# A change to a kernel

A Trainium2 kernel in Tile. Each change is traced through the code before it is run; then its result is given, and at the end why.

## The inputs

From the reference program:

~~~python
D_MODEL = 1024
BATCH = 1
SEQ = 512
DEPTH = 2
DEC_BATCH = 8
DEC_SEQ = 4
PAST_LEN = 512
PAGE_SIZE = 128
N_MIXERS = 2
N_ATTN_LAYERS = (DEPTH + 1) // 2
N_RET_LAYERS = DEPTH // 2
ATT_HEADS = 8
ATT_KV_HEADS = 2
ATT_HEAD_DIM = D_MODEL // ATT_HEADS
ATT_GROUP = ATT_HEADS // ATT_KV_HEADS
IDX_HEADS = 4
IDX_DIM = 64
TOPK_MAX = 256
Q_BLOCK = 128
ATT_SPLITS = (ATT_HEADS * ATT_HEAD_DIM, ATT_KV_HEADS * ATT_HEAD_DIM, ATT_KV_HEADS * ATT_HEAD_DIM,
              IDX_HEADS * IDX_DIM, IDX_DIM, IDX_HEADS)
ATT_IN_DIM = sum(ATT_SPLITS)
NUM_BUCKETS = 32
MAX_DISTANCE = 128
RET_HEADS = D_MODEL // 256
RET_KEY_DIM = D_MODEL // RET_HEADS
RET_VAL_DIM = 2 * RET_KEY_DIM
RET_CHUNK = 128
RET_IN_DIM = 2 * RET_HEADS * RET_KEY_DIM + 2 * RET_HEADS * RET_VAL_DIM
D_FF = 4 * D_MODEL
EPS = 1e-6
kernel_name = "dsa_retention_hybrid_step"
F32 = jnp.float32
_drawn_inputs = setup_inputs
def setup_inputs(seed: int = 0) -> dict:
    key = jax.random.key(seed)
    ks = jax.random.split(key, 20)
    n_pages = PAST_LEN // PAGE_SIZE
    n_used = DEC_BATCH * n_pages
    n_phys = n_used + n_used // 4
    nrm = lambda kk, shape, s: jax.random.normal(kk, shape, F32) * s
    page_table = jax.random.permutation(ks[0], n_phys)[:n_used].reshape(DEC_BATCH, n_pages).astype(jnp.int32)
    return {
        "x_prompt": nrm(ks[1], (BATCH, SEQ, D_MODEL), 1.0),
        "x_sample": nrm(ks[2], (DEC_BATCH, DEC_SEQ, D_MODEL), 1.0),
        "cache_k": nrm(ks[3], (N_ATTN_LAYERS, n_phys, PAGE_SIZE, ATT_KV_HEADS, ATT_HEAD_DIM), 1.0),
        "cache_v": nrm(ks[4], (N_ATTN_LAYERS, n_phys, PAGE_SIZE, ATT_KV_HEADS, ATT_HEAD_DIM), 1.0),
        "cache_kidx": nrm(ks[5], (N_ATTN_LAYERS, n_phys, PAGE_SIZE, IDX_DIM), 1.0),
        "state_ret": nrm(ks[6], (N_RET_LAYERS, DEC_BATCH, RET_HEADS, RET_KEY_DIM, RET_VAL_DIM), 0.1),
        "page_table": page_table,
        "rel_bias": nrm(ks[7], (NUM_BUCKETS, ATT_HEADS), 0.3),
        "ln_mix": 1.0 + nrm(ks[8], (DEPTH, D_MODEL), 0.01),
        "ln_mlp": 1.0 + nrm(ks[9], (DEPTH, D_MODEL), 0.01),
        "att_w_in": nrm(ks[10], (N_ATTN_LAYERS, D_MODEL, ATT_IN_DIM), D_MODEL ** -0.5),
        "att_q_gain": 1.0 + nrm(ks[11], (N_ATTN_LAYERS, ATT_HEAD_DIM), 0.01),
        "att_k_gain": 1.0 + nrm(ks[12], (N_ATTN_LAYERS, ATT_HEAD_DIM), 0.01),
        "att_w_out": nrm(ks[13], (N_ATTN_LAYERS, ATT_HEADS * ATT_HEAD_DIM, D_MODEL), (ATT_HEADS * ATT_HEAD_DIM) ** -0.5),
        "ret_w_in": nrm(ks[14], (N_RET_LAYERS, D_MODEL, RET_IN_DIM), D_MODEL ** -0.5),
        "ret_w_out": nrm(ks[15], (N_RET_LAYERS, RET_HEADS * RET_VAL_DIM, D_MODEL), (RET_HEADS * RET_VAL_DIM) ** -0.5),
        "mlp_w_in": nrm(ks[16], (DEPTH, D_MODEL, D_FF), D_MODEL ** -0.5),
        "mlp_w_out": nrm(ks[17], (DEPTH, D_FF, D_MODEL), D_FF ** -0.5),
    }
def setup_inputs(seed=0):
    import zlib
    import numpy as np
    out = dict(_drawn_inputs(seed))
    spreads = {}
    factors = {'ln_mlp': 4.383, 'att_q_gain': 8.0, 'att_k_gain': 6.089}
    for name, (base, spread) in spreads.items():
        noise = np.random.default_rng([zlib.crc32(name.encode()), seed]).standard_normal(out[name].shape)
        drawn = base * np.exp(spread * noise) if base else spread * noise
        out[name] = __import__('jax').numpy.asarray(drawn.astype(out[name].dtype))
    for name, factor in factors.items():
        out[name] = (out[name] * factor).astype(out[name].dtype)
    return out
~~~

## The kernel

This version passes the check below. Parts that the changes do not touch are left out, as marked.

~~~python
import math
from contextlib import ExitStack
import numpy as np
import concourse.bass as bass
import concourse.tile as tile
from concourse import mybir
from concourse._compat import with_exitstack
from concourse.masks import make_identity
import concourse._compat as _compat
def _warn_once_fixed(msg, *args, **kwargs):
    kwargs.pop("level", None)
_compat.warn_once_per_call_stack = _warn_once_fixed
# ... lines 13 to 18 left out
FT = mybir.dt.float32
FR = mybir.dt.float32r
BF = mybir.dt.bfloat16
I32 = mybir.dt.int32
AF = mybir.ActivationFunctionType
OP = mybir.AluOpType
D = 1024
KT = 8
SP = 512
NB = 8
TS = 4
NS = NB * TS
T = SP + NS
HALF = T // 2
TP = 640
# ... lines 34 to 36 left out
EPS = 1e-6
NEG = -1e30
CAUSAL = -3.0e38
# ... lines 40 to 46 left out
RH = 4
NBK = 643
BLK_OFF = (0, 128, 384, 768)
# ... lines 50 to 59 left out
def shape_constants():
# ... lines 61 to 65 left out
    lg = np.log1p(-np.exp2(-5.0 - np.arange(RH)))
# ... lines 67 to 103 left out
    strip = np.where(d[None] >= 0, np.exp(lg[:, None, None] * np.maximum(d, 0)[None]) / 16, 0.0)
# ... lines 105 to 117 left out
def decoder_step(ctx, tc, x_prompt, x_sample, cache_k, cache_v, cache_kidx, state_ret, page_table,
                 rel_bias, ln_mix, ln_mlp, att_w_in, att_q_gain, att_k_gain, att_w_out, ret_w_in,
                 ret_w_out, mlp_w_in, mlp_w_out, c_all, c_rot, c_ret, c_bkt,
                 y_prompt, y_sample, k_prompt, v_prompt, kidx_prompt, ret_prompt,
                 k_sample, v_sample, kidx_sample, ret_sample):
    nc = tc.nc
# ... lines 124 to 130 stand in the diff
    PS = {}
    def open_psum(st, name, mm, a, b):
        pool = st.enter_context(tc.tile_pool(name=name, bufs=1, space=bass.MemoryType.PSUM))
        PS.update(pool=pool, mm=mm, a=a, b=b)
    def ps_mm():
        return PS["pool"].tile([128, 2, 512], FT, name="mm", tag="mm", bufs=PS["mm"])
    def ps_a():
        return PS["pool"].tile([128, 512], FT, name="pa", tag="pa", bufs=PS["a"])
    def ps_b():
        return PS["pool"].tile([128, 512], FT, name="pb", tag="pb", bufs=PS["b"])
    def raw_tile():
        return wp.tile([128, 2048], FT, name="raw", tag="raw", bufs=3)
    def hs_tile(dt=FR):
        return hsp.tile([128, T], dt, name="hs", tag="hs")
    def xs_tile(dt=FR):
        return xsp.tile([128, T], dt, name="xs", tag="xs")
    def halves(ps, rows=slice(0, 128)):
        return ps[rows, :, :HALF]
# ... lines 149 to 155 stand in the diff
                amount -= next(gens[0])
            except StopIteration:
                gens.pop(0)
        return min(amount, 0.0) if gens else 0.0
    def tick():
        for g in list(follow):
            try:
# ... lines 163 to 170 stand in the diff
                try:
# ... lines 172 to 192 stand in the diff
    A.dma_start(grow[32:33, :], att_q_gain)
    A.dma_start(grow[33:34, :], att_k_gain)
    ident = base.tile([128, 128], FT, name="ident")
    make_identity(nc, ident)
    ones = base.tile([128, 128], FT, name="ones")
    G.memset(ones, 1.0)
    xT = [base.tile([128, T], FT, name=f"x{k}") for k in range(KT)]
# ... lines 200 to 202 left out
    sqp = base.tile([128, TP], FT, name="sqp")
    G.memset(sqp, 0.0)
    gains = base.tile([128, 34], FT, name="gains")
    RB = base.tile([128, T], FT, name="RB")
    v1 = base.tile([128, 8], FT, name="v1")
    ca = base.tile([128, NCA], FT, name="ca")
    ptab = base.tile([1, NB * NPG], I32, name="ptab")
    def cst(name, rows=128):
# ... lines 211 to 224 stand in the diff
            V.scalar_tensor_tensor(out[:, :n], b[:, :n], 1.5, y, op0=OP.add, op1=OP.mult)
            y = out[:, :n]
        return out
    def token_sums(src):
        ps = ps_b()
        for b in range(5):
            PE.matmul(ps[:, b:b + 1], src[:, 128 * b:128 * (b + 1)], ones[:, 0:1], start=True, stop=True)
        return ps
    def diagonals(r):
        dg = tmp.tile([128, 4, 128], FT, name="dg", bufs=1)
        ds = tmp.tile([NS, NS], FT, name="ds")
        for b in range(4):
            V.tensor_scalar(dg[:, b, :], ident, r[:, b:b + 1], None, op0=OP.mult)
        V.tensor_scalar(ds, ident[:NS, :NS], r[:NS, 4:5], None, op0=OP.mult)
        return dg, ds
    def spread(dgs):
        dg, ds = dgs
        pa, pb = ps_a(), ps_b()
        PE.matmul(pa, ones, dg.rearrange("p b n -> p (b n)"), start=True, stop=True)
# ... lines 244 to 252 stand in the diff
        A.activation(RB[:, :512], a, AF.Copy)
        V.tensor_copy(RB[:, 512:], b)
        if then:
            then()
    def take_x(k, gi):
        xh, xl = XS[k] = (xs_tile(), xs_tile())
        g = gains[:, gi * 8 + k:gi * 8 + k + 1]
        A.activation(xh, xT[k], AF.Identity, scale=g)
        V.scalar_tensor_tensor(xl, xT[k], g, xh.bitcast(FT), op0=OP.mult, op1=OP.subtract)
        sq = tmp.tile([128, T], FT, name="sq")
        A.activation(sq, xT[k], AF.Square)
        if k == 0:
            G.tensor_copy(acc[:, :T], sq)
# ... lines 266 to 274 left out
        eng.tensor_tensor(l, view, h.bitcast(FT), op=OP.subtract)
        return h, l
    def block(src, k0, nk, c0, cols, xs, evac, m=128, eng=None):
# ... lines 278 to 286 left out
        units = []
        for u in range(cols // (m * per)):
            units.append(dict(load=view, split=lambda u=u: split_w(view()[:, :, m * per * u:m * per * (u + 1)], eng or V),
                              first=per * u, tiles=per, m=m, xs=xs, evac=evac))
        return units
    def run(units):
        hl = None
        for i, u in enumerate(units):
            if hl is None:
                hl = u["split"]()
            nxt = units[i + 1]["split"]() if i + 1 < len(units) else None
            if i + 2 < len(units):
                units[i + 2]["load"]()
            m = u["m"]
            for t in range(u["tiles"]):
                xs = u["xs"]() if callable(u["xs"]) else u["xs"]
                ps = ps_mm()
                n = len(xs)
                for k in range(n):
                    xh, xl = xs[k]
                    for w, xx in ((hl[0], (xh, xl)), (hl[1], (xh,))):
                        for x in xx:
                            for c in range(2):
                                PE.matmul(ps[:m, c, :HALF], w[:, k, m * t:m * (t + 1)], x[:, HALF * c:HALF * (c + 1)],
                                          start=(k == 0 and w is hl[0] and x is xh),
                                          stop=(k == n - 1 and w is hl[1]))
                    if k % 2:
                        if k == n - 1:
                            g = u["evac"](u["first"] + t, ps)
                            if g is not None:
                                next(g)
                                follow.append(g)
                        tick()
            hl = nxt
    def dense8(src, c0, cols, evac, m=128, eng=None):
        return block(src, 0, 8, c0, cols, XS, evac, m, eng)
    def dense4(src, k0, xs, evac, eng=None):
        return block(src, k0, 4, 0, 512, xs, evac, eng=eng) + \
            block(src, k0, 4, 512, 512, xs, lambda m, ps: evac(m + 4, ps), eng=eng)
    def add_to_x(done=None):
        def evac(m, ps):
            V.tensor_tensor(two(xT[m]), halves(ps), two(xT[m]), op=OP.add)
            if done:
                return done(m)
# ... lines 331 to 333 left out
        V.tensor_tensor(dst_l, src, dst_h.bitcast(FT), op=OP.subtract)
    with ExitStack() as st:
        ap = st.enter_context(tc.tile_pool(name="att", bufs=1))
        open_psum(st, "att_ps", 2, 2, 2)
        w_in = att_w_in[0]
        pg = ps_a()
        PE.transpose(pg[:, :34], grow, ident[:34, :34])
        V.tensor_copy(gains, pg[:, :34])
# ... lines 342 to 350 stand in the diff
        SY.dma_start(ca, c_all)
        SY.dma_start(ptab, page_table.rearrange("b n -> (b n)").rearrange("(o n) -> o n", o=1))
        follow.append(finish_norm())
        brow_d = dram.tile([HEADS, 128, NBK], FT, name="brow_d")
        def make_bias():
            rb = ap.tile([32, HEADS], FT, name="rb")
            SY.dma_start(rb, rel_bias)
            for c, (lo, hi) in enumerate(((0, 512), (512, NBK))):
                n = hi - lo
                oh = raw_tile()[:32, :1024].rearrange("p (a n) -> p a n", a=2)
                SY.dma_start(oh[:, :, :n], c_bkt[:, :, lo:hi])
                yield 0.1
                pbk = ps_a()
                PE.matmul(pbk[:8, :n], rb, oh[:, 0, :n], start=True, stop=True)
                brow = ap.tile([8, 512], FT, name="brow", tag="KT", bufs=6)
                V.tensor_tensor(brow[:, :n], pbk[:8, :n], oh[:8, 1, :n], op=OP.add)
                SY.dma_start(brow_d[:, :, lo:hi], brow[:, None, :n].to_broadcast([HEADS, 128, n]))
                yield 0.5
        qiT = [hs_tile(FT) for _ in range(2)]
# ... lines 370 to 376 stand in the diff
            G.memset(t, 0.0)
        def ev_qi(i, ps):
            V.tensor_tensor(two(qiT[i]), halves(ps), two(RB), op=OP.mult)
            for s in range(2):
                hi = 2 * i + s
                G.tensor_copy(qis[i][64 * s:64 * s + 64, :, :, 4 * hi:4 * hi + 4],
                              qiT[i][64 * s:64 * s + 64, SP:].rearrange("p (g j t) -> p g j t", g=2, j=4))
        def ev_kw(i, ps):
            V.tensor_tensor(two(kw), halves(ps, slice(0, 68)), two(RB[:68]), op=OP.mult)
            yield
            for c, (lo, hi) in enumerate(((0, 512), (512, T))):
                ps = ps_a()
                PE.matmul(ps[:, :hi - lo], cst("seldup", 68), kw[:, lo:hi], start=True, stop=True)
                A.activation(kiT[:, lo:hi], ps[:, :hi - lo], AF.Copy)
            ps = ps_b()
            for b in range(5):
                n = 128 if b < 4 else NS
                PE.transpose(ps[:n, 68 * b:68 * (b + 1)], kw[:, 128 * b:128 * b + n], ident[:68, :68])
            A.activation(kitok[:, :4, :], ps[:, :272].rearrange("p (b d) -> p b d", b=4), AF.Copy)
# ... lines 396 to 402 stand in the diff
            for hi in range(4):
                r0 = 64 * (hi % 2)
                ps = ps_a()
                PE.matmul(ps[:, :W], qiT[hi // 2][r0:r0 + 64, 128 * blk:128 * (blk + 1)],
                          kiT[r0:r0 + 64, :W], start=True, stop=True)
                rl = hs_tile(FT)[:, :W]
                A.activation(rl, ps[:, :W], AF.Relu)
                wi = kitok[:, blk, 64 + hi:65 + hi]
                if hi == 0:
                    V.tensor_scalar(sc, rl, wi, None, op0=OP.mult)
                else:
                    V.scalar_tensor_tensor(sc, rl, wi, sc, op0=OP.mult, op1=OP.add)
# ... lines 415 to 423 stand in the diff
                V.match_replace(out=sc, in_to_replace=m8, in_values=sc, imm_value=TAKEN)
                yield W / 480
            o = BLK_OFF[blk] - 128
            V.tensor_scalar(nmask[:, o:o + W], sc, PRESENT, NEG, op0=OP.is_gt, op1=OP.mult)
# ... lines 428 to 432 left out
        nsel = ap.tile([NS, T], BF, name="nsel")
        el = ap.tile([NS, 2, 128], BF, name="el")
        def load_kidx():
            kid["t"] = raw_tile().rearrange("p (b n d) -> p b n d", b=NB, n=NPG)
            for j in range(NB * NPG):
                r = SY.value_load(ptab[0:1, j:j + 1], min_val=0, max_val=cache_k.shape[1] - 1)
# ... lines 439 to 444 stand in the diff
                PE.matmul(ps[:, :4], ei[:, gr, :], kitok[:NS, 4, 64:68], start=True, stop=True)
                wj = tmp.tile([128, 4], FT, name="wj")
                wc = tmp.tile([128, 1], FT, name="wc")
# ... lines 448 to 483 left out
            V.tensor_copy(ss[:, :HALF], pscore[:NS, 0, :HALF])
            V.tensor_copy(ss[:, HALF:SP], pscore[:NS, 1, :SP - HALF])
# ... lines 486 to 494 stand in the diff
                yield 1.3
            V.max(out=s8, in_=ss[:, :T])
            V.memset(s8[:, TOPK_S % 8:], DUMMY)
            V.match_replace(out=ss, in_to_replace=s8, in_values=ss, imm_value=TAKEN)
# ... lines 499 to 505 stand in the diff
            A.activation(two(z), halves(ps), AF.Copy)
# ... lines 507 to 541 stand in the diff
        gq = ap.tile([128, 1], FT, name="gq")
        V.tensor_scalar(gq, gains[:, 32:33], 128.0 ** -0.5, None, op0=OP.mult)
        Qs = []
        for g in range(KVH):
            t = ap.tile([128, 2, 4, HEADS, TS], FT, name=f"Qs{g}")
# ... lines 547 to 567 stand in the diff
                                    op=OP.add)
            def softmax(h):
                s = H[h]
                mx = tmp.tile([128, 4], FT, name="mx")
                sm = tmp.tile([128, 4], FT, name="sm")
                for blk in range(4):
# ... lines 574 to 581 stand in the diff
                for blk in range(4):
                    A.activation(s["P"][blk], s["P"][blk], AF.Exp, bias=mx[:, blk:blk + 1], scale=1.0,
                                 accum_out=sm[:, blk:blk + 1])
                V.reciprocal(sm, sm)
                for blk in range(4):
                    G.tensor_scalar(s["P"][blk], s["P"][blk], sm[:, blk:blk + 1], 1.0, op0=OP.mult, op1=OP.mult)
            def values(h):
                s = H[h]
                PT = []
                for j in range(4):
                    n = 128 * (4 - j)
                    ps = ps_b()
                    for blk in range(j, 4):
                        PE.transpose(ps[:, 128 * (blk - j):128 * (blk - j + 1)],
                                     s["P"][blk][:, 128 * j:128 * (j + 1)], ident)
                    t = ap.tile([128, n], FT, name=f"PT{j}", tag="KT", bufs=6)
                    if j % 2:
                        V.tensor_copy(t, ps[:, :n])
                    else:
                        A.activation(t, ps[:, :n], AF.Copy)
                    PT.append(t)
                    yield 0.06 * (4 - j)
                po = ps_a()
                for j in range(4):
# ... lines 606 to 623 stand in the diff
                for h in range(HEADS):
                    SY.dma_start(bs[32 * j + 4 * h:32 * j + 4 * h + 4, :],
                                 bass.AP(tensor=brow_d.tensor, offset=brow_d.offset + h * 128 * NBK + 3,
                                         ap=[[NBK - 1, 4], [1, 516]]))
        def gather(cache, b0):
            t = raw_tile().rearrange("p (b n d) -> p b n d", b=2, n=NPG)
            for i in range(2 * NPG):
                SY.dma_start(t[:, i // NPG, i % NPG, :],
                             cache[0][bass.ds(pages[NPG * b0 + i], 1)].rearrange("o s g d -> (o s) (g d)"))
            return t
# ... lines 634 to 640 stand in the diff
            nb = tmp.tile([128, NS], FT, name="nb")
            V.tensor_tensor(nb.rearrange("p (b t) -> p b t", b=NB),
                            bs[:, None, SP:SP + TS].to_broadcast([128, NB, TS]),
                            cst("newmask").rearrange("p (g b t) -> p g b t", g=2, b=NB)[:, gr], op=OP.add)
            V.scalar_tensor_tensor(Ps[:, :HALF], pm[:, 0, :HALF], NEG, bs[:, :HALF], op0=OP.mult, op1=OP.add)
            V.scalar_tensor_tensor(Ps[:, HALF:SP], pm[:, 1, :SP - HALF], NEG, bs[:, HALF:SP], op0=OP.mult, op1=OP.add)
            V.scalar_tensor_tensor(Ps[:, SP:], pm[:, 1, SP - HALF:HALF], NEG, nb, op0=OP.mult, op1=OP.add)
            yield 0.4
            pl = ps_mm()
            for g in range(KVH):
                kts = []
                for j in range(4):
# ... lines 653 to 659 stand in the diff
                        A.activation(t, ps, AF.Copy)
                    kts.append(t)
                    yield 0.3
                for c, (lo, hi) in enumerate(((0, HALF), (HALF, SP))):
# ... lines 664 to 678 left out
            V.tensor_scalar(Ps, Ps, sm, None, op0=OP.mult)
            Vc = [gather(cache_v, 4 * gr), gather(cache_v, 4 * gr + 2)]
            for _ in range(4):
                yield 1.0
            pt, pn = ps_b(), ps_b()
# ... lines 684 to 690 stand in the diff
            yield 1.0
            po = ps_b()
            for n in range(NPG):
                for j in range(4):
                    PE.matmul(po[32 * j:32 * (j + 1), :256], PTs[:, 128 * n + 32 * j:128 * n + 32 * (j + 1)],
# ... lines 696 to 702 left out
            for g in range(KVH):
                PE.transpose(pt[:, 128 * g:128 * (g + 1)], ot[:, 128 * g:128 * (g + 1)], ident)
# ... lines 705 to 707 left out
                              [:, :, 4 * g:4 * g + 4, :])
            yield 0.2
# ... lines 710 to 736 stand in the diff
    def mlp(l, done):
        with ExitStack() as st:
            mp = st.enter_context(tc.tile_pool(name=f"mlp{l}", bufs=2))
            open_psum(st, f"mlp_ps{l}", 3, 1, 1)
            follow.append(finish_norm())
            H = {}
            def up(c):
                H[c] = []
                def ev(i, ps):
                    r = mp.tile([128, T], FT, name="r")
                    V.scalar_tensor_tensor(two(r), halves(ps), 0.0, two(RB), op0=OP.max, op1=OP.mult)
                    A.activation(r, r, AF.Square)
                    hh, hl = hs_tile(), hs_tile()
# ... lines 750 to 753 left out
            units = up(0)
# ... lines 755 to 761 left out
    with ExitStack() as st:
        rp = st.enter_context(tc.tile_pool(name="ret", bufs=1))
        open_psum(st, "ret_ps", 2, 2, 2)
        w_in = ret_w_in[0]
        rot = rp.tile([128, 2, T], FT, name="rot")
        SY.dma_start(rot, c_rot)
        def scale_rot():
            for i in range(2):
                V.tensor_tensor(rot[:, i, :], rot[:, i, :], RB, op=OP.mult)
        follow.append(finish_norm(scale_rot))
        gam4 = [float(np.exp(np.log1p(-np.exp2(-5.0 - h)) * 4.0)) for h in range(RH)]
        qarr = []
        atsr = []
        for i in range(2):
            t = rp.tile([128, 2, 2, 4, 32], FT, name=f"qarr{i}")
            G.memset(t, 0.0)
            qarr.append(t)
            t = rp.tile([NS, 4, 32], FT, name=f"atsr{i}")
            G.memset(t, 0.0)
            atsr.append(t)
        ST = {}
        def rotated(c0, name, s, key, after):
            def ev(i, ps):
                cos, sin = two(rot[:, 0, :]), two(rot[:, 1, :])
                if i == 0:
                    out = s[key] = [rp.tile([128, T], FT, name=f"{name}{j}", bufs=1) for j in range(2)]
                    V.tensor_tensor(two(out[0]), halves(ps), cos, op=OP.mult)
                    V.tensor_tensor(two(out[1]), halves(ps), sin, op=OP.mult)
                    yield
                else:
                    out = s[key]
                    b_ = rp.tile([128, T], FT, name="rotb", tag="tz", bufs=3)
                    V.tensor_tensor(two(b_), halves(ps), sin, op=OP.mult)
                    G.tensor_tensor(out[0], out[0], b_, op=OP.subtract)
                    c_ = rp.tile([128, T], FT, name="rotc", tag="tz", bufs=3)
                    V.tensor_tensor(two(c_), halves(ps), cos, op=OP.mult)
                    G.tensor_tensor(out[1], out[1], c_, op=OP.add)
                    yield
                    yield
                    yield
                    yield from after()
            return dense8(w_in, c0, 256, ev)
        def project(h):
            s = ST[h] = {"v": [], "vf": None, "g": []}
            def after_k():
                kr = s["k"]
# ... lines 808 to 831 left out
            def after_q():
# ... lines 833 to 840 left out
            def ev_v(e, ps):
                if e == 0:
                    s["v"] += [rp.tile([128, 512], FT, name="vtk", bufs=6) for _ in range(4)]
                    s["vf"] = rp.tile([128, 512], FT, name="vf", bufs=1)
                vt, vf = s["v"], s["vf"]
                z = rp.tile([128, T], FT, name="vz", tag="tz", bufs=3)
                V.tensor_tensor(two(z), halves(ps), two(RB), op=OP.mult)
                vr = rp.tile([128, 4, NS], FT, name="vrep")
                G.tensor_copy(vr, z[:, None, SP:].to_broadcast([128, 4, NS]))
                yield
                pa = ps_a()
                for j in range(4):
                    PE.transpose(pa[:, 128 * j:128 * (j + 1)], z[:, 128 * j:128 * (j + 1)], ident)
                for j in range(4):
                    (A.copy if j % 2 else V.tensor_copy)(vt[j][:, 128 * e:128 * (e + 1)], pa[:, 128 * j:128 * (j + 1)])
                pb = ps_b()
                PE.transpose(pb[:, :128], vr.rearrange("p r n -> p (r n)"), ident)
                A.activation(vf[:, 128 * e:128 * (e + 1)], pb[:, :128], AF.Copy)
                if e == 3:
                    vst = s["vst"] = rp.tile([128, 512], FR, name="vst", bufs=1)
                    A.activation(vst, vf, AF.Copy)
                    for r in (1, 3):
                        V.tensor_tensor(vst[32 * r:32 * (r + 1), :], vf[32 * r:32 * (r + 1), :],
                                        vst[32 * r:32 * (r + 1), :].bitcast(FT), op=OP.subtract)
            def strip_load():
# ... lines 866 to 875 stand in the diff
                V.tensor_tensor(two(u), halves(ps), two(RB), op=OP.mult)
                g = hs_tile(FT)
                A.activation(g, u, AF.Sigmoid)
                G.tensor_tensor(g, g, u, op=OP.mult)
                ST[h]["g"].append(g)
            units = []
# ... lines 882 to 884 left out
        def core(h):
            s = ST[h]
            kr, qr, vt, vf, strip = s["k"], s["q"], s["v"], s["vf"], s["strip"]
# ... lines 888 to 976 left out
            for dt in range(2):
# ... lines 978 to 984 left out
                if dt == 0:
                    sums = token_sums(sqp)
                    vv = tmp.tile([128, 8], FT, name="vv")
# ... lines 988 to 994 left out
            for e in range(4):
                g = s["g"][e]
                V.tensor_tensor(g, g, ro, op=OP.mult)
                oh_, ol_ = hs_tile(), hs_tile()
                split_into(oh_, ol_, g)
                s["o"].append((oh_, ol_))
            yield 1.0
        def wout(h):
# ... lines 1003 to 1010 stand in the diff
            side.clear()
        run(project(0))
        settle()
        for h in range(RH):
            during(gate(h) + (wout(h - 1) if h else []) + (project(h + 1) if h + 1 < RH else []), [core(h)], 0.85)
        run(wout(RH - 1))
        settle()
    yo = ctx.enter_context(tc.tile_pool(name="yo", bufs=2))
    def emit(m):
        yield
        pa, pb = ps_a(), ps_b()
# ... lines 1022 to 1038 left out
def kernel(**inputs):
# ... lines 1040 to 1045 left out
    for name in _INS + _CONSTS:
        a = np.ascontiguousarray(given[name])
        arrays[f"in_{name}_dram"] = a
        args.append(nc.dram_tensor(f"in_{name}_dram", a.shape, mybir.dt.from_np(a.dtype), kind="ExternalInput").ap())
    for i, (shape, dtype) in enumerate(_OUTS):
        dt = mybir.dt.from_np(np.dtype(dtype))
        args.append(nc.dram_tensor(f"out_{i}_dram", shape, dt, kind="ExternalOutput").ap())
# ... lines 1053 to 1056 left out
~~~

## The check

Each version is built for the chip and then run in the instruction-level simulator with its race detector on. The run must end, and the outputs must be finite and agree with the reference within bounds. A version can fail by a data race, a semaphore race, a deadlock, NaN or inf, wrong values, a read of memory that it has not written, or a refusal by the build. The simulator fills memory that was never written with NaN and refuses most reads of bytes that still belong to an earlier tile. Tile gives a tile its slot at its first write; tiles of one tag take their slots in the order in which the code first writes them, while other ready work may be reordered; a deadlock over slots is found when the kernel is built.

## Change 1, to the kernel above

~~~diff
--- before.py
+++ after.py
@@ -124,7 +124,7 @@
     V, A, G, PE, SY = nc.vector, nc.scalar, nc.gpsimd, nc.tensor, nc.sync
     base = ctx.enter_context(tc.tile_pool(name="base", bufs=1))
     wp = ctx.enter_context(tc.tile_pool(name="wp", bufs=2))
-    hsp = ctx.enter_context(tc.tile_pool(name="hsp", bufs=17))
+    hsp = ctx.enter_context(tc.tile_pool(name="hsp", bufs=16))
     xsp = ctx.enter_context(tc.tile_pool(name="xsp", bufs=16))
     tmp = ctx.enter_context(tc.tile_pool(name="tmp", bufs=2))
     dram = ctx.enter_context(tc.tile_pool(name="dram", bufs=1, space=bass.MemoryType.DRAM))
@@ -149,7 +149,6 @@
     def two(ap):
         return ap.rearrange("p (c n) -> p c n", c=2)
     follow, side = [], []
-    credit = [0.0, 0.0]
     def advance(gens, amount):
         while gens and amount > 0:
             try:
@@ -163,8 +162,8 @@
                 next(g)
             except StopIteration:
                 follow.remove(g)
-        for i, (gens, rate) in enumerate(side):
-            credit[i] = advance(gens, credit[i] + rate)
+        for s in side:
+            s[2] = advance(s[0], s[2] + s[1])
     def settle():
         while follow:
             for g in list(follow):
@@ -172,21 +171,24 @@
                     next(g)
                 except StopIteration:
                     follow.remove(g)
-    def drain(*lists):
-        live = [list(g) for g in lists]
+    def drain(first, *others):
+        live = [first, *others]
         spent = [0.0] * len(live)
-        while any(live):
+        while first:
             i = min((n for n in range(len(live)) if live[n]), key=lambda n: spent[n])
             try:
                 spent[i] += next(live[i][0])
             except StopIteration:
                 live[i].pop(0)
-    xin = [raw_tile() for _ in range(2)]
-    for i in range(4):
-        (SY if i % 2 == 0 else A).dma_start(xin[i // 2][:, 1024 * (i % 2):1024 * (i % 2 + 1)],
-                                            x_prompt[0, 128 * i:128 * (i + 1), :])
-    xin_s = raw_tile()
-    SY.dma_start(xin_s[:NS, :D], x_sample.rearrange("b t d -> (b t) d"))
+    xin, xin_s = [], []
+    for c in range(4):
+        xin.append([hs_tile(FT)[:, :512].rearrange("p (b d) -> p b d", b=2) for _ in range(2)])
+        for i in range(2):
+            (A if i else SY).dma_start(xin[c][i], x_prompt[0, 256 * i:256 * (i + 1), 256 * c:256 * (c + 1)]
+                                       .rearrange("(b p) d -> p b d", p=128))
+        if c % 2 == 0:
+            xin_s.append(hs_tile(FT)[:NS, :512])
+            SY.dma_start(xin_s[-1], x_sample[:, :, 256 * c:256 * (c + 2)].rearrange("b t d -> (b t) d"))
     grow = base.tile([34, 128], FT, name="grow")
     A.dma_start(grow[0:16, :], ln_mix.rearrange("l (k p) -> (l k) p", p=128))
     A.dma_start(grow[16:32, :], ln_mlp.rearrange("l (k p) -> (l k) p", p=128))
@@ -211,14 +213,14 @@
         lo, hi = _CA[name]
         return ca[:rows, lo:hi]
     def rsqrt(x, n):
-        h = tmp.tile([128, 8], I32, name="rsh")
+        h = tmp.tile([128, 20], I32, name="rsh")
         V.tensor_scalar(h[:, :n], x.bitcast(I32), 1, None, op0=OP.logical_shift_right)
-        yi = tmp.tile([128, 8], I32, name="rsi")
+        yi = tmp.tile([128, 20], I32, name="rsi")
         V.tensor_scalar(yi[:, :n], h[:, :n], -1.0, 1597463007.0, op0=OP.mult, op1=OP.add)
         y = yi[:, :n].bitcast(FT)
-        a = tmp.tile([128, 8], FT, name="rsa")
-        b = tmp.tile([128, 8], FT, name="rsb")
-        out = tmp.tile([128, 8], FT, name="rso")
+        a = tmp.tile([128, 20], FT, name="rsa")
+        b = tmp.tile([128, 20], FT, name="rsb")
+        out = tmp.tile([128, 20], FT, name="rso")
         for _ in range(3):
             V.tensor_tensor(a[:, :n], y, y, op=OP.mult)
             V.scalar_tensor_tensor(b[:, :n], a[:, :n], -0.5, x, op0=OP.mult, op1=OP.mult)
@@ -244,9 +246,11 @@
         PE.matmul(pb[:, :NS], ones[:NS, :], ds, start=True, stop=True)
         return pa, pb[:, :NS]
     def finish_norm(then=None):
+        yield
         ps = token_sums(acc)
         V.tensor_scalar(v1[:, :5], ps[:, :5], 1.0 / D, EPS, op0=OP.mult, op1=OP.add)
         dgs = diagonals(rsqrt(v1[:, :5], 5))
+        yield
         yield
         yield
         a, b = spread(dgs)
@@ -342,9 +346,9 @@
         for k in range(KT):
             ps = ps_mm()
             for b in range(4):
-                src = xin[b // 2].rearrange("p (b d) -> p b d", b=2)[:, b % 2, 128 * k:128 * (k + 1)]
+                src = xin[k // 2][b // 2][:, b % 2, 128 * (k % 2):128 * (k % 2 + 1)]
                 PE.transpose(ps[:, 0, 128 * b:128 * (b + 1)], src, ident)
-            PE.transpose(ps[:, 1, :NS], xin_s[:NS, 128 * k:128 * (k + 1)], ident[:NS, :NS])
+            PE.transpose(ps[:, 1, :NS], xin_s[k // 4][:, 128 * (k % 4):128 * (k % 4 + 1)], ident[:NS, :NS])
             V.tensor_copy(xT[k][:, :SP], ps[:, 0, :])
             V.tensor_copy(xT[k][:, SP:], ps[:, 1, :NS])
             take_x(k, 0)
@@ -370,7 +374,7 @@
         kw = hs_tile(FT)[:68]
         kiT = hs_tile(FT)
         kitok = ap.tile([128, 5, 68], FT, name="kitok")
-        SC = {}
+        SC, ready = {}, set()
         nmask = ap.tile([128, 1152], BF, name="nmask")
         qis = [ap.tile([128, 2, 4, 32], FT, name=f"qis{it}") for it in range(2)]
         for t in qis:
@@ -396,7 +400,8 @@
             A.activation(kitok[:NS, 4, :], ps[:NS, 272:340], AF.Copy)
             SY.dma_start(kidx_prompt[0, 0].rearrange("(b p) d -> p b d", p=128), kitok[:, :4, :64])
             SY.dma_start(kidx_sample[0].rearrange("b t d -> (b t) d"), kitok[:NS, 4, :64])
-            side.append((deferred, 1.0))
+            side.append([deferred, 1.0, 0.0])
+            side.append([picks, 1.0, 0.0])
         def scores(blk):
             W = 128 * (blk + 1)
             sc = SC[blk] = ap.tile([128, 512], FT, name="sc", tag="KT", bufs=6)[:, :W]
@@ -415,9 +420,12 @@
                 yield W / 600
             G.affine_select(sc[:, W - 128:], sc[:, W - 128:], pattern=[[-1, 128]], compare_op=OP.is_ge,
                             fill=CAUSAL, base=0, channel_multiplier=1)
+            ready.add(blk)
         m8 = ap.tile([128, 8], FT, name="m8")
         def select(blk):
             W = 128 * (blk + 1)
+            while blk not in ready:
+                yield 0.5
             sc = SC[blk]
             for _ in range(TOPK // 8):
                 V.max(out=m8, in_=sc)
@@ -439,6 +447,8 @@
                 pages.append(r)
                 SY.dma_start(kid["t"][:, j // NPG, j % NPG, :],
                              cache_kidx[0][bass.ds(r, 1)].rearrange("o s d -> (o s) d"))
+                if j % 4 == 3:
+                    yield 0.5
         def sample_scores():
             for gr in range(2):
                 ps = ps_b()
@@ -486,9 +496,12 @@
             V.tensor_tensor(ss[:, SP:T], pscore[:NS, 1, SP - HALF:HALF], cst("s01", NS), op=OP.mult)
             V.tensor_tensor(ss[:, SP:T], ss[:, SP:T], cst("sneg", NS), op=OP.add)
             V.memset(ss[:, T:], DUMMY)
+            ready.add("sample")
             yield 1.8
         s8 = ap.tile([NS, 8], FT, name="s8")
         def sample_select():
+            while "sample" not in ready:
+                yield 0.5
             for _ in range(TOPK_S // 8):
                 V.max(out=s8, in_=ss[:, :T])
                 V.match_replace(out=ss[:, :T], in_to_replace=s8, in_values=ss[:, :T], imm_value=TAKEN)
@@ -499,7 +512,7 @@
             V.tensor_scalar(nsel, ss[:, :T], PRESENT, None, op0=OP.is_gt)
             yield 1.6
         kT = [ap.tile([128, T], FT, name=f"kT{g}") for g in range(KVH)]
-        ktok = ap.tile([128, 5, 256], FT, name="ktok", tag="ktok")
+        ve = ap.tile([128, 5], FT, name="ve")
         vtok = ap.tile([128, 5, 256], FT, name="vtok")
         def head_norm(ps, gain, out):
             z = hs_tile(FT)
@@ -507,35 +520,37 @@
             A.activation(sqp[:, :T], z, AF.Square)
             yield
             s = token_sums(sqp)
-            e1 = tmp.tile([128, 8], FT, name="e1")
-            V.tensor_scalar(e1[:, :5], v1[:, :5], EPS, None, op0=OP.mult)
             vv = tmp.tile([128, 8], FT, name="vv")
-            V.scalar_tensor_tensor(vv[:, :5], s[:, :5], 1.0 / 128, e1[:, :5], op0=OP.mult, op1=OP.add)
+            V.scalar_tensor_tensor(vv[:, :5], s[:, :5], 1.0 / 128, ve[:, :5], op0=OP.mult, op1=OP.add)
             dgs = diagonals(rsqrt(vv[:, :5], 5))
+            yield
+            yield
             yield
             yield
             a, b = spread(dgs)
             V.scalar_tensor_tensor(out[:, :SP], z[:, :SP], gain, a, op0=OP.mult, op1=OP.mult)
             V.scalar_tensor_tensor(out[:, SP:], z[:, SP:], gain, b, op0=OP.mult, op1=OP.mult)
-        def to_tokens(src, dst, g):
+        def to_tokens(src, dst):
             pa, pb = ps_a(), ps_b()
             for b in range(4):
                 PE.transpose(pa[:, 128 * b:128 * (b + 1)], src[:, 128 * b:128 * (b + 1)], ident)
             PE.transpose(pb[:NS, :128], src[:, SP:], ident)
-            A.activation(dst[:, :4, 128 * g:128 * (g + 1)], pa.rearrange("p (b d) -> p b d", b=4), AF.Copy)
-            A.activation(dst[:NS, 4, 128 * g:128 * (g + 1)], pb[:NS, :128], AF.Copy)
+            A.activation(dst[:, :4, :], pa.rearrange("p (b d) -> p b d", b=4), AF.Copy)
+            A.activation(dst[:NS, 4, :], pb[:NS, :128], AF.Copy)
         def ev_k(g, ps):
+            if g == 0:
+                V.tensor_scalar(ve, v1[:, :5], EPS, None, op0=OP.mult)
             yield from head_norm(ps, gains[:, 33:34], kT[g])
             yield
-            to_tokens(kT[g], ktok, g)
-            if g:
-                SY.dma_start(k_prompt[0, 0].rearrange("(b p) g d -> p b (g d)", p=128), ktok[:, :4, :])
-                SY.dma_start(k_sample[0].rearrange("b t g d -> (b t) (g d)"), ktok[:NS, 4, :])
+            ktok = ap.tile([128, 5, 128], FT, name="ktok", tag="ktok")
+            to_tokens(kT[g], ktok)
+            SY.dma_start(k_prompt[0, 0, :, g, :].rearrange("(b p) d -> p b d", p=128), ktok[:, :4, :])
+            SY.dma_start(k_sample[0, :, :, g, :].rearrange("b t d -> (b t) d"), ktok[:NS, 4, :])
         def ev_v(g, ps):
             z = hs_tile(FT)
             V.tensor_tensor(two(z), halves(ps), two(RB), op=OP.mult)
             yield
-            to_tokens(z, vtok, g)
+            to_tokens(z, vtok[:, :, 128 * g:128 * (g + 1)])
             if g:
                 SY.dma_start(v_prompt[0, 0].rearrange("(b p) g d -> p b (g d)", p=128), vtok[:, :4, :])
                 SY.dma_start(v_sample[0].rearrange("b t g d -> (b t) (g d)"), vtok[:NS, 4, :])
@@ -547,21 +562,45 @@
             G.memset(t, 0.0)
             Qs.append(t)
         qT = {}
+        qv = ap.tile([128, 8, 5], FT, name="qv")
+        QR = [None] * 2
         def ev_q(h, ps):
-            q = hs_tile(FT)
-            yield from head_norm(ps, gq, q)
-            G.tensor_copy(Qs[h // 4][:, :, :, h, :], q[:, SP:].rearrange("p (g j t) -> p g j t", g=2, j=4))
-            qT[h] = q
+            q = qT[h] = hs_tile(FT)
+            A.activation(two(sqp[:, :T]), halves(ps), AF.Square)
+            A.activation(two(q), halves(ps), AF.Identity, scale=gq)
+            yield
+            yield
+            sums = token_sums(sqp)
+            V.scalar_tensor_tensor(qv[:, h, :], sums[:, :5], 1.0 / 128, ve, op0=OP.mult, op1=OP.add)
+            if h % 4 == 3:
+                g = h // 4
+                r = ap.tile([128, 4, 5], FT, name=f"qr{g}")
+                V.tensor_copy(r.rearrange("p h b -> p (h b)"),
+                              rsqrt(qv[:, 4 * g:4 * g + 4, :].rearrange("p h b -> p (h b)"), 20))
+                QR[g] = r
+                dq = ap.tile([NS, 4, NS], FT, name="dq")
+                V.tensor_tensor(dq, ident[:NS, None, :NS].to_broadcast([NS, 4, NS]),
+                                r[:NS, :, 4:5].to_broadcast([NS, 4, NS]), op=OP.mult)
+                yield
+                yield
+                yield
+                pq = ps_b()
+                PE.matmul(pq[:, :128], ones[:NS, :], dq.rearrange("p h n -> p (h n)"), start=True, stop=True)
+                for i in range(4):
+                    V.tensor_tensor(Qs[g][:, :, :, 4 * g + i, :],
+                                    qT[4 * g + i][:, SP:].rearrange("p (g j t) -> p g j t", g=2, j=4),
+                                    pq[:, 32 * i:32 * (i + 1)].rearrange("p (g j t) -> p g j t", g=2, j=4), op=OP.mult)
         OS = {}
         def prompt_heads(hs):
             H = {}
             def masks(h):
                 s = H[h] = {}
-                s["strip"] = ap.tile([128, 512], FT, name="strip", bufs=3)
+                s["strip"] = ap.tile([128, 512], FT, name="strip", bufs=2)
                 SY.dma_start(s["strip"], bass.AP(tensor=brow_d.tensor, offset=brow_d.offset + h * 128 * NBK + 131,
                                                  ap=[[NBK - 1, 128], [1, 512]]))
-                p0, p1, p2 = xs_tile(FT), xs_tile(FT), xs_tile(FT)
-                s["P"] = (p0[:, :128], p1[:, :256], p0[:, 128:512], p2[:, :512])
+                P = ap.tile([128, 1280], FT, name="P", bufs=3)
+                s["P"] = [P[:, BLK_OFF[blk]:BLK_OFF[blk] + 128 * (blk + 1)] for blk in range(4)]
+                G.tensor_copy(s["P"][0], s["strip"][:, 384:])
                 for blk in range(1, 4):
                     o = BLK_OFF[blk] - 128
                     G.tensor_tensor(s["P"][blk], nmask[:, o:o + 128 * (blk + 1)], s["strip"][:, 384 - 128 * blk:],
@@ -574,8 +613,9 @@
                     W = 128 * (blk + 1)
                     ps = ps_a()
                     PE.matmul(ps[:, :W], qT[h][:, 128 * blk:128 * (blk + 1)], kT[h // 4][:, :W], start=True, stop=True)
-                    V.tensor_tensor_reduce(out=s["P"][blk], in0=ps[:, :W],
-                                           in1=s["P"][blk] if blk else s["strip"][:, 384:], scale=1.0, scalar=CAUSAL,
+                    lg = ap.tile([128, W], FT, name="lg", tag="KT", bufs=6)
+                    A.activation(lg, ps[:, :W], AF.Identity, scale=QR[h // 4][:, h % 4, blk:blk + 1])
+                    V.tensor_tensor_reduce(out=s["P"][blk], in0=lg, in1=s["P"][blk], scale=1.0, scalar=CAUSAL,
                                            op0=OP.add, op1=OP.max, accum_out=mx[:, blk:blk + 1])
                     yield 0.22 * (blk + 1)
                 V.tensor_scalar(mx, mx, -1.0, None, op0=OP.mult)
@@ -606,18 +646,19 @@
                     PE.matmul(po[:, 128 * j:], vtok[:, j, 128 * (h // 4):128 * (h // 4 + 1)], PT[j],
                               start=(j == 0), stop=(j == 3))
                     yield 0.22 * (4 - j)
-                oh_, ol_ = hs_tile(), hs_tile()
+                oh_, ol_ = (xs_tile(), xs_tile()) if h in (2, 3) else (hs_tile(), hs_tile())
                 OS[h] = (oh_, ol_)
                 split_into(oh_[:, :SP], ol_[:, :SP], po)
             n = len(hs)
-            masks(hs[0])
-            for i in range(n + 2):
-                if i + 1 < n:
-                    masks(hs[i + 1])
+            for h in hs[:2]:
+                masks(h)
+            for i in range(n + 1):
                 if i < n:
                     yield from softmax(hs[i])
-                if i >= 2:
-                    yield from values(hs[i - 2])
+                if i >= 1:
+                    yield from values(hs[i - 1])
+                if i + 2 < n:
+                    masks(hs[i + 2])
         bs = ap.tile([128, 516], FT, name="bs", tag="ktok")
         def load_bs():
             for j in range(4):
@@ -634,7 +675,7 @@
         osT = ap.tile([128, HEADS, NB, TS], FT, name="osT")
         def sample_group(gr):
             K = [gather(cache_k, 4 * gr), gather(cache_k, 4 * gr + 2)]
-            Ps = ap.tile([128, T], FT, name="Ps", bufs=2)
+            Ps = ap.tile([128, T], FT, name="Ps")
             pm = ps_mm()
             for c in range(2):
                 PE.matmul(pm[:, c, :HALF], el[:, gr, :], nsel[:, HALF * c:HALF * (c + 1)], start=True, stop=True)
@@ -653,7 +694,7 @@
                     ps = ps_b()
                     for n in range(NPG):
                         PE.transpose(ps[:, 128 * n:128 * (n + 1)], K[j // 2][:, j % 2, n, 128 * g:128 * (g + 1)], ident)
-                    t = hs_tile(FT)[:, :512]
+                    t = xs_tile(FT)[:, :512]
                     if j % 2:
                         V.tensor_copy(t, ps)
                     else:
@@ -684,7 +725,7 @@
             for n in range(NPG):
                 PE.transpose(pt[:, 128 * n:128 * (n + 1)], Ps[:, 128 * n:128 * (n + 1)], ident)
             PE.transpose(pn[:NS, :128], Ps[:, SP:], ident)
-            PTs = hs_tile(FT)
+            PTs = xs_tile(FT)
             A.activation(PTs[:, :SP], pt, AF.Copy)
             PTn = ap.tile([NS, 128], FT, name="PTn")
             V.tensor_copy(PTn, pn[:NS, :128])
@@ -710,27 +751,33 @@
         def sample_into(h):
             s = osT[:, h].rearrange("p b t -> p (b t)")
             split_into(OS[h][0][:, SP:], OS[h][1][:, SP:], s)
-        deferred = [scores(1), scores(2), scores(3), make_bias(), sample_scores()]
+        deferred = [scores(1), scores(2), scores(3), load_kidx(), make_bias(), sample_scores()]
         picks = [select(1), select(2), select(3), sample_select()]
-        load_kidx()
+        heads = [prompt_heads(range(4)), prompt_heads(range(4, 8))]
+        def queries(g):
+            units = []
+            for c in range(2):
+                units += dense8(w_in, 512 * g + 256 * c, 256, lambda i, ps, c=c: ev_q(4 * g + 2 * c + i, ps), eng=G)
+            return units
         run(dense8(w_in, 1536, 256, ev_qi) + dense8(w_in, 1792, 68, ev_kw, m=68)
-            + dense8(w_in, 1024, 256, ev_k, eng=G) + dense8(w_in, 1280, 256, ev_v, eng=G))
-        side.append((picks, 0.9))
-        units = []
-        for c in range(4):
-            units += dense8(w_in, 256 * c, 256, lambda i, ps, c=c: ev_q(2 * c + i, ps), eng=G)
-        run(units)
+            + dense8(w_in, 1024, 256, ev_k, eng=G) + dense8(w_in, 1280, 256, ev_v, eng=G) + queries(0))
         settle()
         side.clear()
+        drain(deferred, picks)
+        drain(picks)
         load_bs()
-        drain(deferred, picks)
-        drain([prompt_heads(range(4))], [sample_group(0), sample_group(1)])
+        side.append([heads[:1], 1.6, 0.0])
+        run(queries(1))
+        settle()
+        heads[:1] = side.pop()[0]
+        drain([sample_group(0), sample_group(1)], heads)
         for h in range(4):
             sample_into(h)
-        side.append(([prompt_heads(range(4, 8))], 1.6))
+        side.append([heads, 1.6, 0.0])
         run(dense4(att_w_out[0], 0, lambda: [OS[i] for i in range(4)], add_to_x()))
-        drain(*[s[0] for s in side])
+        settle()
         side.clear()
+        drain(heads)
         for h in range(4, 8):
             sample_into(h)
         run(dense4(att_w_out[0], 4, lambda: [OS[4 + i] for i in range(4)], add_to_x(lambda m: take_x(m, 2))))
@@ -866,10 +913,11 @@
                 s["strip"] = rp.tile([128, 544], FT, name="strip", bufs=2)
                 SY.dma_start(s["strip"], c_ret[h])
             strip_load()
-            units = rotated(1024 + 256 * h, "kr", s, "k", after_k) + rotated(256 * h, "qr", s, "q", after_q)
+            kq = rotated(1024 + 256 * h, "kr", s, "k", after_k) + rotated(256 * h, "qr", s, "q", after_q)
+            v = []
             for half in range(2):
-                units += dense8(w_in, 2048 + 512 * h + 256 * half, 256, lambda i, ps, o=2 * half: ev_v(o + i, ps))
-            return units
+                v += dense8(w_in, 2048 + 512 * h + 256 * half, 256, lambda i, ps, o=2 * half: ev_v(o + i, ps))
+            return kq + v if h else v + kq
         def gate(h):
             def ev_g(i, ps):
                 u = rp.tile([128, T], FT, name="gu", tag="tz", bufs=3)
@@ -1003,8 +1051,7 @@
             return dense4(ret_w_out[0], 4 * h, lambda: ST[h]["o"],
                           add_to_x((lambda m: take_x(m, 3)) if h == RH - 1 else None))
         def during(units, gens, rate):
-            side.append((gens, rate))
-            credit[0] = 0.0
+            side.append([gens, rate, 0.0])
             run(units)
             settle()
             drain(gens)
~~~

### Trace

1. Hunks in order.
- `hsp` 17 to 16 slots of tag `hs`.
- `credit` moves into `side` entries; `drain` stops when `first` is empty.
- `xin`, `xin_s` become ten `hs` tiles.
- `rsqrt` scratch 8 to 20 columns; one more yield at each end of `finish_norm`.
- `ready` set; `picks` joins `side` inside `ev_kw`; `load_kidx` becomes a deferred generator.
- `ktok` per group `[128,5,128]`, tag `ktok`, bufs 1; new `ve`.
- `ev_q` rewritten: `sqp`, `qv`, `qr0/1`, `dq`, `pq` (tag `pb`), `Qs`.
- `strip` bufs 2; `P` `[128,1280]` bufs 3; `lg` in tag `KT`; outputs of heads 2, 3 in `xs`; new pipeline order.
- `Ps` bufs 1; sample `t`, `PTs` move to `xs`.
- New driver; retention order `v + kq` for h=0.

2. Input load. For k=5: `xin[2][b//2][:, b%2, 128:256]` is columns 512+128..768, tokens 256*(b//2)+128*(b%2)+p. Correct. `xin_s[1]` (c=2) holds columns 512:1024, and k=5 reads 128:256 of it, columns 640:768. Ten of 16 slots, all read in this loop.

3. Tick counts. An 8-deep tile gives 4 ticks (k=1,3,5,7); evac comes before the last. First run: 2+1+2+2+4 = 11 tiles, 44 ticks. `finish_norm` has four yields, so RB is written at tick 5. `ev_qi(0)` is traced at k=7 of tile 0, before tick 4, and reads `two(RB)`. Question: is RB read unwritten? Recount: `follow.append(finish_norm())` adds an unstarted generator. Tick 1 (k=1) runs to the new leading `yield`. Tick 2 (k=3) runs `token_sums`, `rsqrt`, `diagonals`, and stops at the first of the yields after it. The diff shows `+ yield`, `yield`, `yield`: three yields after `diagonals`, four in all. Tick 3 (k=5) reaches the second of those. Then at k=7 `u["evac"]` runs, ahead of `tick()`.

4. Tested against the passing version. There: tick 1 runs to yield 1, tick 2 to yield 2, tick 3 runs `spread` and `A.activation(RB[:, :512], a, AF.Copy)`, then evac at k=7 reads RB. That fits exactly, with no slack, given 4 ticks per tile. In the new version tick 4 reaches the last yield and tick 5 (tile 1, k=1) writes RB.

5. Does "tile" match a full 8-deep contraction? `dense8` passes `xs=XS`, and `n = len(xs)`. `take_x` fills `XS[k]` for k in `range(KT)`; the definition of XS is left out, and `block(src, 0, 8, ...)` loads 8 k-tiles, so n=8. `run` calls `tick()` only under `if k % 2`. No `settle()` stands in the printed driver between `follow.append(finish_norm())` and the first `run`. The generators in `deferred` and `picks` are unstarted and do not tick.

6. The diff hunk for `finish_norm` covers new lines 246 to 256 and the kernel listing continues at `A.activation(RB[:, :512], a, AF.Copy)`; old lines 244 to 252 are: matmul, return, def, `ps`, tensor_scalar, `dgs`, yield, yield, `a, b`. Nine lines, two yields in the old. The new one adds two, confirming four.

7. Consequence. `ev_qi` is a plain function: `V.tensor_tensor(two(qiT[i]), halves(ps), two(RB), op=OP.mult)` is traced at once, with i=0 after three ticks. RB is `base.tile([128, T], FT, name="RB")`; its only printed writers are the two lines in `finish_norm`. Lines 200 to 202 are left out. In trace order the read precedes the first write. Tile tracks dependencies in trace order, so the later write gets a write-after-read edge and the read executes on bytes never written, on every schedule. The tile has no slot yet at that read; how the builder treats such a read the Trainium skill does not say. If the read is let through, 128×544 unwritten values enter `qiT[0]`, then `qis[0]`, `scores` and the top-k masks.

8. Other users of `finish_norm`.
- `mlp`: the first `ev` reads `two(RB)` at k=7 of tile 0, after 3 ticks. RB still holds the previous norm's factors: finite and wrong for the first 128 hidden units.
- Retention, h=0: `v + kq` puts `ev_v(0)` first, reading `two(RB)` after 3 ticks: stale again, from MLP 0. `rot` is scaled at tick 5, long before the `kr` tile.
These come later than step 7.

9. `ve`. Written in `ev_k(0)` at tile 3's evac from `v1[:, :5]`, which was written at tick 2. `head_norm` and `ev_q` read it later. Shape `[128,5]` matches.

10. `sqp` in `ev_q`. Square at evac of tile h; the evac tick reaches the second yield; the next tick runs `token_sums(sqp)`, three ticks before the next evac overwrites it. `ev_k(0)` sums at its evac tick. Columns T..640 remain zero by `G.memset(sqp, 0.0)`.

11. Query scale. `q` holds gq·raw; `lg` applies `QR[h//4][:, h%4, blk]` per token partition, which is the logits' partition axis. `rsqrt(..., 20)` fits 20 columns. `pq[:, 32*i:32*(i+1)]` spreads head i's sample factors; one PSUM input on V is legal. `QR[0]` is set before `settle()` ends the first run; `QR[1]` before `heads[1]` can start, by the `settle()` after `run(queries(1))`.

12. `ktok` tag. `ktok` g=0, g=1, then `bs` in `load_bs()` after the run; each predecessor's readers (output DMAs) are traced earlier. `bs` (2064 B) fits the 2560 B slot.

13. `P`, `strip`. `masks(0)`, `masks(1)`, then `masks(i+2)` after `values(i-1)`: P of i, i+1, i+2 live, three slots. Each strip is read only within `masks`. `BLK_OFF[3]+512 = 1280` fits. Block 0 is written by `G.tensor_copy(s["P"][0], ...)`.

14. Slot pressure. `raw` (3 slots): `kid["t"]` holds one while weight units cycle; its readers in `sample_scores` are partly left out. `xs`: all 16 slots are held by XS until `queries(1)` ends; `values(2)` may take two during it, at rate 1.6 over 16 ticks (25.6 units). softmax costs about 2.2 plus, values 0.6+2.2; reaching the end of `values(2)` costs about 4×2.2+3×2.8 = 17.2, near tick 11 of 16. Its `split_into` (V and another engine) waits on an XS release by later matmuls. Those matmuls need `mm` slots freed by ScalarE evacs and `G` splits; the scheduler may reorder ready work, so a deadlock is possible but not shown. `hs`: qT 8, OS 0,1,4.. pairs up to 12 as qT frees; tight at 16, not summed fully because frees interleave.

15. Weighing. The certain fault is step 7: `ev_qi(0)` reads RB before any write, on the first tile of the first run. Slot deadlocks (step 14) would be found at build, earlier, but are only possible. Stale RB in step 8 comes later. The read of unwritten RB is expected to be reported as a read of unwritten memory, with NaN or a build refusal as less likely forms.

Verdict before the run: it reads memory that it has not written, or goes out of bounds (chance of passing: 6 in 100).

### Result

The version read memory that it had not written, or went out of bounds.

~~~text
RuntimeError: Attempt to read data for sbuf tensor RB_117 (id: 30) accessed memory that's uninitialized
~~~

## Trying a fix

Step 7 found it, on the counts of steps 3 and 6. `RB_117` in the message is the base tile `RB`; `ev_qi(0)` reads it after three ticks, while the fourth `yield` moves its first write to tick 5. At most two yields may precede `spread(dgs)`, which also cures both stale reads of step 8.

~~~diff
--- before.py
+++ after.py
@@ -251,6 +251,4 @@
         V.tensor_scalar(v1[:, :5], ps[:, :5], 1.0 / D, EPS, op0=OP.mult, op1=OP.add)
         dgs = diagonals(rsqrt(v1[:, :5], 5))
-        yield
-        yield
         yield
         a, b = spread(dgs)
~~~

The leading `yield` stays; sums and diagonals fall on tick 2, and `spread` with both RB writes on tick 3, before the evac at k=7, for attention, both MLPs and retention. No slot is added. The remaining risk is a fault the early stop hid. The `sqp`, `dg` and `QR` orders hold on a recount, so passing is more likely than not. Chance of passing: 77 in 100.

The patched version passed the check.

The run confirms that moving the writes of `RB` to tick 3 removes the reported read; the patched version was not run on a chip. It is a cure, since the factors are now written before the first evacuation reads them. No run tested the stale reads in `mlp` and retention alone. The patch takes out one yield that the change added and one that stood there before it. The leading yield stays, so one yield stands between `diagonals` and `spread`, where the changed version had three and the passing kernel two. For the MLPs the tick count also rests on the left-out lines that run the units of `up`. Holding evacuations back in `run` until the writes of `RB` are traced should also put the writes first.

## Why change 1 failed

Tile takes dependencies from trace order, so a write traced after a read cannot supply that read. The order comes from `run`, which traces `evac` at k=7 of the first tile after three ticks, while the four yields in `finish_norm` put the writes of `RB` at tick 5. Before the change, two yields in `finish_norm` let both writes of `RB` be traced at k=5, which protected this line.

By the code, a chip would be harmed too (not run): `qiT[0]` would be scaled by leftover SBUF bytes, altering two of the four index heads' scores that feed the top-k masks.

The trace in hindsight. Steps 3, 4 and 6 hold and decided it, and step 7 followed them to the read. Step 1 misplaces one of the added yields: one opens `finish_norm`, but the other stands before `spread(dgs)`, not at the generator's end; step 3 has it right. The message settles step 15's doubt about the form of the report: uninitialized memory, not NaN or a refusal. Step 14's slot deadlock did not appear, here or in the patched version, whose patch alters no `bufs`. Step 5 rested on the left-out definition of `XS` and body of `block`, step 8 on the left-out `mlp` driver, and step 14 on the partly left-out `sample_scores`.

To carry over. When a change adds yields to a generator that is advanced by a loop's ticks, recount the tick on which its write is traced against the tick on which the first reader is traced, at every place the generator is started. Tile orders accesses by trace order, so a read traced first does not wait for the write.
